# A change to a kernel

A Trainium2 kernel in Tile for eight cores. Each change is traced through the code before it is run; then its result is given, and at the end why.

## The reference

~~~python
import jax, jax.numpy as jnp
from jax import lax
import numpy as np
D_MODEL = 2048
BATCH = 1
SEQ = 256
DEPTH = 1
GLA_HEADS = 4
GLA_KEY_DIM = D_MODEL // 2
GLA_VALUE_DIM = D_MODEL
GLA_HEAD_K = GLA_KEY_DIM // GLA_HEADS
GLA_HEAD_V = GLA_VALUE_DIM // GLA_HEADS
GK_RANK = 16
GATE_LOGIT_NORMALIZER = 16.0
CHUNK = 64
CONV_WIDTH = D_MODEL
CONV_K = 3
FFN_HIDDEN = ((8 * D_MODEL + 3 * 256 - 1) // (3 * 256)) * 256
EPS = 1e-6
IN_SPLITS = [
    GLA_KEY_DIM,
    GLA_KEY_DIM,
    GLA_VALUE_DIM,
    GLA_VALUE_DIM,
    GK_RANK,
    CONV_WIDTH,
    CONV_WIDTH,
    CONV_WIDTH,
    D_MODEL,
    D_MODEL,
]
IN_COLS = int(sum(IN_SPLITS))
SPLIT_IDX = [int(i) for i in np.cumsum(IN_SPLITS)[:-1]]
kernel_name = "hybrid_gla_shortconv_gated_merge"
def rmsnorm(x, w):
    xf = x.astype(jnp.float32)
    y = xf * lax.rsqrt(jnp.mean(xf * xf, axis=-1, keepdims=True) + EPS)
    return (y * w.astype(jnp.float32)).astype(x.dtype)
def gla_chunked(q, k, v, log_g):
    b_, s, h, dk = q.shape
    dv = v.shape[-1]
    n = s // CHUNK
    f32 = jnp.float32
    def chunks(t):
        return t.astype(f32).reshape(b_, n, CHUNK, h, t.shape[-1]).transpose(1, 0, 3, 2, 4)
    qc = chunks(q) * (dk ** -0.5)
    kc = chunks(k)
    vc = chunks(v)
    gc = chunks(log_g)
    bcum = jnp.cumsum(gc, axis=3)
    b_last = bcum[..., -1:, :]
    q_dec = qc * jnp.exp(bcum)
    k_dec = kc * jnp.exp(-bcum)
    k_to_end = kc * jnp.exp(b_last - bcum)
    causal = jnp.tril(jnp.ones((CHUNK, CHUNK), dtype=bool))
    scores = jnp.einsum('nbhik,nbhjk->nbhij', q_dec, k_dec)
    scores = jnp.where(causal, scores, 0.0)
    o_intra = jnp.einsum('nbhij,nbhjv->nbhiv', scores, vc)
    def step(state, inp):
        q_d, k_e, v_n, decay = inp
        o_inter = jnp.einsum('bhik,bhkv->bhiv', q_d, state)
        state = state * decay[:, :, 0, :, None] + jnp.einsum('bhjk,bhjv->bhkv', k_e, v_n)
        return state, o_inter
    state0 = jnp.zeros((b_, h, dk, dv), f32)
    _, o_inter = lax.scan(step, state0, (q_dec, k_to_end, vc, jnp.exp(b_last)))
    o = o_intra + o_inter
    return o.transpose(1, 0, 3, 2, 4).reshape(b_, s, h, dv)
def causal_depthwise_conv(u, w):
    s = u.shape[1]
    up = jnp.pad(u, ((0, 0), (CONV_K - 1, 0), (0, 0)))
    return sum(up[:, j:j + s, :] * w[j] for j in range(CONV_K))
def hybrid_mixer(h, w_in, w_gk_up, b_gk_up, gla_norm_w, conv_w, w_out):
    b_, s, _ = h.shape
    proj = jnp.einsum('bsd,de->bse', h, w_in)
    (q, k, v, g_out, gk_low, gate_b, gate_c, xc, merge_a, merge_b) = jnp.split(proj, SPLIT_IDX, axis=-1)
    gk = jnp.einsum('bsr,rk->bsk', gk_low, w_gk_up) + b_gk_up
    log_g = jax.nn.log_sigmoid(gk.astype(jnp.float32)) / GATE_LOGIT_NORMALIZER
    o = gla_chunked(q.reshape(b_, s, GLA_HEADS, GLA_HEAD_K),
                    k.reshape(b_, s, GLA_HEADS, GLA_HEAD_K),
                    v.reshape(b_, s, GLA_HEADS, GLA_HEAD_V),
                    log_g.reshape(b_, s, GLA_HEADS, GLA_HEAD_K))
    o = rmsnorm(o, gla_norm_w).astype(h.dtype)
    y_a = (o * jax.nn.silu(g_out.reshape(b_, s, GLA_HEADS, GLA_HEAD_V))).reshape(b_, s, GLA_VALUE_DIM)
    y_b = gate_b * causal_depthwise_conv(gate_c * xc, conv_w)
    merged = jax.nn.sigmoid(merge_a) * y_a + jax.nn.sigmoid(merge_b) * y_b
    return jnp.einsum('bse,ed->bsd', merged, w_out)
def swiglu(h, w_gate_up, w_down):
    gu = jnp.einsum('bsd,df->bsf', h, w_gate_up)
    gate, up = jnp.split(gu, [FFN_HIDDEN], axis=-1)
    return jnp.einsum('bsf,fd->bsd', jax.nn.silu(gate) * up, w_down)
def setup_float32(seed: int = 0) -> dict:
    key = jax.random.key(0)
    ks = jax.random.split(key, 12)
    f32 = jnp.float32
    nrm = lambda k, shape, scale: jax.random.normal(k, shape, f32) * scale
    return {
        "x": nrm(ks[0], (BATCH, SEQ, D_MODEL), 1.0),
        "mix_norm_w": 1.0 + nrm(ks[1], (DEPTH, D_MODEL), 0.02),
        "w_in": nrm(ks[2], (DEPTH, D_MODEL, IN_COLS), D_MODEL ** -0.5),
        "w_gk_up": nrm(ks[3], (DEPTH, GK_RANK, GLA_KEY_DIM), GK_RANK ** -0.5),
        "b_gk_up": nrm(ks[4], (DEPTH, GLA_KEY_DIM), 0.1),
        "gla_norm_w": 1.0 + nrm(ks[5], (DEPTH, GLA_HEAD_V), 0.02),
        "conv_w": nrm(ks[6], (DEPTH, CONV_K, CONV_WIDTH), CONV_K ** -0.5),
        "w_out": nrm(ks[7], (DEPTH, D_MODEL, D_MODEL), D_MODEL ** -0.5),
        "ffn_norm_w": 1.0 + nrm(ks[8], (DEPTH, D_MODEL), 0.02),
        "w_gate_up": nrm(ks[9], (DEPTH, D_MODEL, 2 * FFN_HIDDEN), D_MODEL ** -0.5),
        "w_down": nrm(ks[10], (DEPTH, FFN_HIDDEN, D_MODEL), FFN_HIDDEN ** -0.5),
        "final_norm_w": 1.0 + nrm(ks[11], (D_MODEL,), 0.02),
    }
def reference_float32(x, mix_norm_w, w_in, w_gk_up, b_gk_up, gla_norm_w, conv_w, w_out,
              ffn_norm_w, w_gate_up, w_down, final_norm_w):
    h = x
    for l in range(DEPTH):
        h = h + hybrid_mixer(rmsnorm(h, mix_norm_w[l]), w_in[l], w_gk_up[l], b_gk_up[l],
                             gla_norm_w[l], conv_w[l], w_out[l])
        h = h + swiglu(rmsnorm(h, ffn_norm_w[l]), w_gate_up[l], w_down[l])
    return rmsnorm(h, final_norm_w)
_drawn_inputs = setup_float32
def setup_float32(seed=0):
    import zlib
    import numpy as np
    out = dict(_drawn_inputs(seed))
    spreads = {}
    factors = {'b_gk_up': 4.433, 'gla_norm_w': 8.0, 'ffn_norm_w': 4.424, 'final_norm_w': 2.909}
    for name, (base, spread) in spreads.items():
        noise = np.random.default_rng([zlib.crc32(name.encode()), seed]).standard_normal(out[name].shape)
        drawn = base * np.exp(spread * noise) if base else spread * noise
        out[name] = __import__('jax').numpy.asarray(drawn.astype(out[name].dtype))
    for name, factor in factors.items():
        out[name] = (out[name] * factor).astype(out[name].dtype)
    return out
def setup_inputs():
    return {k: jnp.asarray(v).astype(jnp.bfloat16) for k, v in setup_float32(0).items()}
def reference(**inputs):
    out = reference_float32(**{k: v.astype(jnp.float32) for k, v in inputs.items()})
    return jax.tree.map(lambda v: v.astype(jnp.bfloat16), out)
~~~

## The kernel

This version passes the check below. Lines that stand in the diff are not repeated here, as marked.

~~~python
import numpy as np
import concourse.bass as bass
from concourse import mybir
from concourse.masks import make_identity
BF = mybir.dt.bfloat16
F32 = mybir.dt.float32
AF = mybir.ActivationFunctionType
ALU = mybir.AluOpType
ET = mybir.EngineType
EPS = 1e-6
ALL8 = ("core_a", "core_b", "hbm")
def input_shard_spec():
    return {
        "b_gk_up": (None, ("core_a", "core_b")),
        "w_gk_up": (None, None, ("core_a", "core_b")),
        "conv_w": (None, None, ALL8),
        "ffn_norm_w": (None, ALL8),
        "gla_norm_w": (None, "hbm"),
        "final_norm_w": (ALL8,),
        "w_out": (None, None, ALL8),
        "w_down": (None, None, ALL8),
    }
def kernel(tc, ins, outs):
    nc = tc.nc
    out = outs[0]
    x, w_in, w_gu = ins["x"], ins["w_in"], ins["w_gate_up"]
    RG = [list(range(8))]
    mm, act, dve, pool_e, sp = nc.tensor.matmul, nc.scalar.activation, nc.vector, nc.gpsimd, nc.sync
    SYNC = mybir.DependencyInfo(mybir.DependencyClass.Sync, mybir.DependencyReason.DATA)
    sb_cm = tc.sbuf_pool(name="sb", bufs=1)
    ps_cm = tc.psum_pool(name="ps", bufs=1)
    with sb_cm as sb, ps_cm as ps:
        def T(shape, dt, name, tag=None):
            return sb.tile(shape, dt, name=name, tag=tag or name)
        def acc(shape, dt=F32, name="acc"):
            return ps.tile(shape, dt, name=name, tag="acc", bufs=5)
        def sm(shape, dt=F32, name="sm"):
            return ps.tile(shape, dt, name=name, tag="sm", bufs=3)
        scr = T([128, 8, 2, 256], BF, "scr")
        ssr = T([8, 2, 256], BF, "ssr")
        mr0 = T([128, 8, 2, 128], BF, "mr0")
        mr1 = [T([128, 8, 128], BF, f"mr1{b}") for b in range(2)]
# ... lines 43 to 49 stand in the diff
                tc.manual_schedule(engines={ET.PE, ET.Activation, ET.DVE, ET.SP, ET.Pool}):
            sems = list(cc.sems)
            def bcast(dst, src, pat):
                s = sems.pop(0)
# ... lines 54 to 76 stand in the diff
                tiles = []
                for i in range(2):
                    tl = T([128, 8, n], BF, f"{name}{i}")
                    wload(tl[:], kview(w_in, i * 8, (i + 1) * 8, bass.ds(pid * n + col0, n)))
                    tiles.append(tl)
                return lambda k, a=0, b=n: tiles[k // 8][:, k % 8, a:b]
            def group1(name, col0, n):
                tl = T([128, 16, n], BF, name)
# ... lines 85 to 94 stand in the diff
            Wgb = group("wgb", 6160, 256)
            Wma = group1("wma", 12304, 256)
            Wg = group1("wg", 4096, 256)
            wo = [T([128, 8, 256], BF, f"wo{i}", tag=f"wv{i}") for i in range(2)]
# ... lines 99 to 105 stand in the diff
                for s in range(8):
# ... lines 107 to 118 stand in the diff
                    wload(gu1[i][:, :, s_ * 384:s_ * 384 + 320], kview(w_gu, i * 8, i * 8 + 8, bass.ds(pid * 704 + s_ * 5632 + 384, 320)))
            wd = [T([128 if c < 5 else 64, 8, 256], BF, f"wd{c}", tag=["wqk0", "wqk1", "wmb0", "wmb1", "wgb0", "wgb1"][c]) for c in range(6)]
            wdv = ins["w_down"][0, :, :].rearrange("(r f) n -> f r n", r=8)
            for c in range(6):
                n = 128 if c < 5 else 64
                wload(wd[c][:], wdv[c * 128:c * 128 + n, :, :])
            fnw = ins["final_norm_w"]
            wfb = T([128, 256], BF, "wfb")
            wload(wfb[:], fnw[None, :].broadcast(0, 128) if hasattr(fnw[None, :], "broadcast") else fnw[None, :].to_broadcast([128, 256]))
            ident = T([128, 128], BF, "ident")
            make_identity(nc, ident[:])
            epsb = T([128, 1], F32, "epsb")
            pool_e.memset(epsb[:], EPS)
            crow2 = T([12, 128], BF, "crow2")
            wgk = T([16, 256], BF, "wgk")
            ones = T([128, 128], BF, "ones")
            pool_e.memset(ones[:], 1.0)
            pool_e.dma_start(out=wgk[:], in_=ins["w_gk_up"][0, :, :])
            pool_e.dma_start(out=crow2[0:2, :], in_=ins["b_gk_up"][0, :].rearrange("(k p) -> k p", p=128))
            pool_e.dma_start(out=crow2[2:4, :], in_=ins["gla_norm_w"][0, :].rearrange("(k p) -> k p", p=128))
            pool_e.dma_start(out=crow2[4:10, :], in_=ins["conv_w"][0, :, :].rearrange("j (k p) -> (j k) p", p=128))
            pool_e.dma_start(out=crow2[10:12, :], in_=ins["ffn_norm_w"][0, :].rearrange("(k p) -> k p", p=128))
            zeros = T([128, 256], F32, "zeros")
            pool_e.memset(zeros[:], 0.0)
            cps = sm([128, 16], BF, "cps")
            nc.tensor.transpose(cps[:], crow[:, :], ident[0:16, 0:16])
            cw = T([128, 16], F32, "cw")
            dve.tensor_copy(cw[:], cps[:])
            pm = T([8, 128], BF, "pm")
            xT = [T([128, 8, 256], BF, f"xT{h}") for h in range(2)]
            xTn = [T([128, 8, 256], BF, f"xTn{h}") for h in range(2)]
            ss = [[T([128, 1], F32, f"ss{t}{h}") for h in range(2)] for t in range(2)]
            junk = T([128, 1024], BF, "junk")
            junk2 = T([128, 1024], BF, "junk2")
            rs = [T([128, 1], F32, f"rs{t}") for t in range(2)]
            def rstd_of(dst, tmp, a, n):
                act(tmp, a, AF.Ln, scale=1.0 / n, bias=epsb[:])
                act(dst, tmp, AF.Exp, scale=-0.5)
            for h in range(2):
                for t in range(2):
                    tp = acc([128, 8, 128], BF, "tpx")
                    for k in range(8):
                        nc.tensor.transpose(tp[:, k, :], xs[t][h][:, k * 128:(k + 1) * 128], ident[:])
                    if (t, h) != (0, 1):
                        dve.tensor_tensor(xT[h][:, :, t * 128:(t + 1) * 128], tp[:],
                                          cw[:, h * 8:h * 8 + 8, None].to_broadcast([128, 8, 128]), op=ALU.mult)
                    else:
                        for k in range(8):
                            act(xT[h][:, k, t * 128:(t + 1) * 128], tp[:, k, :], AF.Copy, scale=cw[:, 8 + k:9 + k])
            for h in range(2):
                act(junk[:], xs[0][h][:], AF.Square, accum_out=ss[0][h][:])
                dve.scalar_tensor_tensor(junk2[:], xs[1][h][:], 1.0, xs[1][h][:], op0=ALU.mult, op1=ALU.mult,
                                         accum_out=ss[1][h][:])
            dgh = [T([128, 128], BF, f"dgh{t}") for t in range(2)]
            dgl = [T([128, 128], BF, f"dgl{t}") for t in range(2)]
            for t in range(2):
                tmp = T([128, 1], F32, f"rtmp{t}")
                dve.tensor_tensor(tmp[:], ss[t][0][:], ss[t][1][:], op=ALU.add)
                rstd_of(rs[t][:], tmp[:], tmp[:], 2048)
                dve.tensor_scalar(dgh[t][:], ident[:], rs[t][:], None, op0=ALU.mult)
                dve.scalar_tensor_tensor(dgl[t][:], ident[:], rs[t][:], dgh[t][:], op0=ALU.mult, op1=ALU.subtract)
            def xk(k, a=0, b=256):
# ... lines 181 to 214 stand in the diff
            gklT = T([16, 256], BF, "gklT")
            act(gklT[:], gkp[:], AF.Copy)
            cps2 = sm([128, 12], BF, "cps2")
# ... lines 218 to 233 stand in the diff
            for d in range(2):
                act(za[:, d, :], psgk[:, d, :], AF.Abs, bias=cw2[:, d:d + 1])
                dve.tensor_scalar(zm[:, d, :], psgk[:, d, :], cw2[:, d:d + 1], 0.0, op0=ALU.add, op1=ALU.min)
            act(za[:], za[:], AF.Exp, scale=-1.0)
            act(za[:], za[:], AF.Ln, bias=1.0)
            dve.tensor_tensor(zm[:], zm[:], za[:], op=ALU.subtract)
            for d in range(2):
                dve.tensor_tensor_scan(B[:, d, :], zm[:, d, :], zeros[:], 0.0, op0=ALU.add, op1=ALU.add)
            pM = T([128, 2], F32, "pM")
            dve.tensor_scalar(pM[:], B[:, :, 191], 1.0 / 16, None, op0=ALU.mult)
# ... lines 244 to 249 stand in the diff
            Bf = Bc[:].rearrange("p d c f -> p d (c f)")
            act(ek[:], Bf, AF.Exp, scale=-1.0 / 16)
            act(eq[:], Bf, AF.Exp, scale=1.0 / 16)
# ... lines 253 to 264 stand in the diff
                uu = T([128, 256], F32, f"u{b}")
                dve.tensor_tensor(uu[:], p[:], xc[b][:], op=ALU.mult)
                u.append(uu)
            def conv(b):
                c1 = T([128, 256], F32, f"cv{b}")
                w0, w1, w2 = (cw2[:, 4 + 2 * j + b:5 + 2 * j + b] for j in range(3))
                dve.tensor_scalar(c1[:], u[b][:], w2, None, op0=ALU.mult)
                dve.scalar_tensor_tensor(c1[:, 1:], u[b][:, :255], w1, c1[:, 1:], op0=ALU.mult, op1=ALU.add)
                dve.scalar_tensor_tensor(c1[:, 2:], u[b][:, :254], w0, c1[:, 2:], op0=ALU.mult, op1=ALU.add)
                cv.append(c1)
            qd = T([128, 2, 256], BF, "qd")
            kd = T([128, 2, 256], BF, "kd")
            ke = T([128, 2, 128], BF, "ke")
            kr = scr[:, bass.ds(hk, 1), :, :].rearrange("p a b f -> p (a b) f")
            qr = scr[:, bass.ds(hd, 1), :, :].rearrange("p a b f -> p (a b) f")
            dve.tensor_tensor(kd[:], kr, ek[:], op=ALU.mult)
            dve.scalar_tensor_tensor(qd[:], qr, 1.0 / 16, eq[:], op0=ALU.mult, op1=ALU.mult)
            dve.tensor_tensor(ke[:], kr[:, :, 0:128], ee[:], op=ALU.mult)
            tmb = []
            def mb_mm(b):
                p = colmm(Wmb, b * 128, name="pmb")
                tt = T([128, 256], F32, f"tmb{b}", tag=["x01", "x10"][b])
                act(tt[:], p[:], AF.Copy)
                tmb.append(tt)
            mb_mm(0)
            psc = sm([128, 384], F32, "psc")
            for j, (kt, ks, qs) in enumerate(((kd, 0, 0), (kd, 128, 128), (ke, 0, 128))):
                for d in range(2):
                    mm(psc[:, j * 128:(j + 1) * 128], lhsT=kt[:, d, ks:ks + 128], rhs=qd[:, d, qs:qs + 128],
                       start=(d == 0), stop=(d == 1))
            S = T([128, 384], BF, "S")
            dve.tensor_copy(S[:], psc[:])
            S2 = T([128, 2, 128], BF, "S2")
            pool_e.affine_select(S2[:], S[:, 0:256].rearrange("p (a f) -> p a f", a=2), pattern=[[0, 2], [1, 128]],
                                 compare_op=ALU.is_ge, fill=0.0, base=0, channel_multiplier=-1)
            conv(0)
            conv(1)
            mb_mm(1)
            pso = sm([128, 2, 256], F32, "pso")
            for b in range(2):
                bs = slice(b * 128, b * 128 + 128)
                mm(pso[:, b, 0:128], lhsT=vt[0][:, bs], rhs=S2[:, 0, :], start=True, stop=True)
                mm(pso[:, b, 128:256], lhsT=vt[0][:, bs], rhs=S[:, 256:384], start=True, stop=False)
                mm(pso[:, b, 128:256], lhsT=vt[1][:, bs], rhs=S2[:, 1, :], start=False, stop=True)
            sqo = T([128, 2, 256], BF, "sqo", tag="qk")
            act(sqo[:], pso[:], AF.Square)
            osb = T([128, 2, 256], F32, "osb", tag="junk")
# ... lines 312 to 322 stand in the diff
                    sss = T([1, 2, 256], BF, "sss")
# ... lines 324 to 329 stand in the diff
                prs = sm([128, 256], F32, "prs")
                for a in range(2):
                    mm(prs[:], lhsT=pm[:], rhs=ssr[:, a, :], start=(a == 0), stop=(a == 1))
                ro = T([128, 256], F32, "ro", tag="rb")
                rstd_of(ro[:], ro[:], prs[:], 512)
                nc.scalar.preload_act_table_set("silu_and_others")
                for b in range(2):
                    act(tmb[b][:], tmb[b][:], AF.Tanh, scale=0.5)
                for b in range(2):
                    y = T([128, 256], F32, f"ya{b}", tag=f"xc{b}")
                    dve.scalar_tensor_tensor(y[:], osb[:, b, :], cw2[:, 2 + b:3 + b], ro[:], op0=ALU.mult, op1=ALU.mult)
                    ya.append(y)
            mg0 = T([128, 2, 128], BF, "mg0")
            mg1 = [T([128, 128], BF, f"mg1{b}") for b in range(2)]
            def ma_act(b, t, p):
                ta = T([128, 128], F32, f"ta{b}{t}", tag=f"ta{b}")
                act(ta[:], p[:], AF.Tanh, scale=0.5)
                return ta
            def g_mm(b, t):
                p = colmm(Wg, b * 128, t0=t * 128, t1=t * 128 + 128, name="pg")
                sg = T([128, 128], F32, f"sg{b}{t}", tag=f"sg{b}")
                act(sg[:], p[:], AF.Silu)
                return sg
            def merge(b, t, ta, sg, dst):
# ... lines 354 to 368 stand in the diff
                sg = g_mm(b, 1)
                merge(b, 1, ta, sg, mg1[b][:])
                bcast(mr1[b][:], mg1[b][:], "R p f -> S p R f")
            nc.scalar.preload_act_table_set("natural_log_exp_and_others")
            pxo = sm([128, 2, 256], BF, "pxo")
            for t in range(2):
                for b in range(2):
                    nc.tensor.transpose(pxo[:, b, t * 128:(t + 1) * 128], xo[:, t, b * 128:(b + 1) * 128], ident[:])
            xoT = T([128, 2, 256], F32, "xoT", tag="junk2")
            dve.tensor_copy(xoT[:], pxo[:])
            xwT = T([128, 2, 256], F32, "xwT", tag="za")
            wf5 = T([128, 2], F32, "wf5")
            dve.tensor_scalar(wf5[:], cw2[:, 10:12], 0.5, None, op0=ALU.mult)
            for b in range(2):
                dve.tensor_scalar(xwT[:, b, :], xoT[:, b, :], cw2[:, 10 + b:11 + b], None, op0=ALU.mult)
            hs = [T([128, 2, 128], BF, f"hs{t}") for t in range(2)]
            h1 = [T([128, 2, 128], F32, f"h1{t}", tag=["qd", "kd"][t]) for t in range(2)]
            ab = [T([128, 2, 128], BF, f"ab{t}") for t in range(2)]
            hsq = [T([128, 2, 128], BF, f"hsq{t}") for t in range(2)]
            def wout_mm(p, t, db, bs, first, last):
                n = 0
                for b in bs:
                    for r in range(8):
                        rhs = mr0[:, r, b, :] if t == 0 else mr1[b][:, r, :]
                        mm(p[:], lhsT=wo[r // 4][:, (r * 2 + b) % 8, db * 128:db * 128 + 128], rhs=rhs,
                           start=(first and n == 0), stop=(last and n == 8 * len(bs) - 1))
# ... lines 395 to 401 stand in the diff
                bcast(hr[:, t], hs[t][:], "R p b f -> S p R b f")
                act(hsq[t][:], h1[t][:], AF.Square)
            ph = [acc([128, 128], F32, f"ph{b}") for b in range(2)]
            for db in range(2):
                wout_mm(ph[db], 0, db, (0, 1), True, True)
                wout_evac(0, db, ph[db])
            wout_post(0)
            ph1 = [acc([128, 128], F32, f"ph{b}") for b in range(2)]
            for db in range(2):
                wout_mm(ph1[db], 1, db, (0,), True, False)
            for db in range(2):
                wout_mm(ph1[db], 1, db, (1,), False, True)
                wout_evac(1, db, ph1[db])
            wout_post(1)
            hss = [T([1, 2, 128], BF, f"hss{t}") for t in range(2)]
            def hsum(t):
                p = sm([1, 128], F32, "phs")
                for b in range(2):
                    mm(p[:], lhsT=ones[:, 0:1], rhs=hsq[t][:, b, :], start=(b == 0), stop=(b == 1))
                act(hss[t][:, 0, :], p[:], AF.Copy)
                dve.tensor_tensor(hss[t][:, 1, :], p[:], hss[t][:, 0, :], op=ALU.subtract)
                bcast(hsr[t][:].rearrange("r a f -> r (a f)"), hss[t][:].rearrange("r a f -> r (a f)"), "R p f -> S (R p) f")
            hsum(0)
            hsum(1)
            h1n = [T([128, 256], F32, f"h1n{t}", tag=f"u{t}") for t in range(2)]
            rhx = T([128, 2, 129], F32, "rhx")
            rt = [rhx[:, t, 128:129] for t in range(2)]
            def hnat(t):
                p = sm([128, 256], BF, "phn")
                for db in range(2):
                    nc.tensor.transpose(p[:, db * 128:(db + 1) * 128], ab[t][:, db, :], ident[:])
                dve.tensor_tensor(h1n[t][:], p[:], xo[:, t, :], op=ALU.add)
            def hrstd(t):
                p = sm([128, 132], F32, "prh")
                for a in range(2):
                    mm(p[:, 0:128], lhsT=ones[0:8, :], rhs=hsr[t][:, a, :], start=(a == 0), stop=(a == 1))
                for a in range(2):
                    mm(p[:, 128:129], lhsT=hsr[t][:, a, :], rhs=ones[0:8, 0:1], start=(a == 0), stop=(a == 1))
                rstd_of(rhx[:, t, :], rhx[:, t, :], p[:, 0:129], 2048)
                if t == 1:
                    nc.scalar.preload_act_table_set("silu_and_others")
            def gw(c, k):
                return gp0[k // 8][:, k % 8, c * 128:c * 128 + 128] if c < 3 else gu1[k // 8][:, k % 8, (c - 3) * 128:(c - 2) * 128]
            def uw(c, k):
                return up0[k // 8][:, k % 8, c * 128:c * 128 + 128] if c < 3 else gu1[k // 8][:, k % 8, 384 + (c - 3) * 128:384 + (c - 2) * 128]
            def gu_mm(p, wf, sl):
                for k in range(16):
                    if sl is None:
                        mm(p[:], lhsT=wf(k), rhs=hr[:, :, k // 2, k % 2, :], start=(k == 0), stop=(k == 15))
                    else:
                        mm(p[:, sl * 128:(sl + 1) * 128], lhsT=wf(k), rhs=hr[:, sl, k // 2, k % 2, :],
                           start=(k == 0), stop=(k == 15))
            aT = [T([128 if c < 5 else 64, 256], BF, f"aT{c}", tag=f"aT{c % 3}") for c in range(6)]
            def glu(c, pg, pu):
                n = 128 if c < 5 else 64
                gt = T([128, 256], F32, f"gt{c}", tag=["eq", "ek"][c % 2])
                dve.tensor_tensor(gt[:n, :].rearrange("p (t f) -> p t f", t=2), pg.rearrange("p (t f) -> p t f", t=2),
                                  rhx[:n, :, 0:128], op=ALU.mult)
                act(gt[:n, :], gt[:n, :], AF.Silu)
                dve.tensor_tensor(aT[c][:], gt[:n, :], pu, op=ALU.mult)
                bcast(ar[c][:], aT[c][:], "R p f -> S p R f")
            pgs = [acc([128, 256], F32, "pgg") for c in range(3)]
            for c in range(3):
                gu_mm(pgs[c], lambda k: gw(c, k), 0)
            hrstd(0)
            hnat(0)
            for c in range(3):
                gu_mm(pgs[c], lambda k: gw(c, k), 1)
            hrstd(1)
            hnat(1)
            for c in range(3):
                pu = acc([128, 256], F32, "puu")
                gu_mm(pu, lambda k: uw(c, k), None)
                glu(c, pgs[c][:], pu[:])
            for i in range(2):
                pool_e.tensor_copy(gu1[i][:, :, 320:384], gu1[i][:, :, 640:704])
            for c in range(3, 5):
                pg = acc([128, 256], F32, "pgg")
                pu = acc([128, 256], F32, "puu")
                gu_mm(pg, lambda k: gw(c, k), None)
                gu_mm(pu, lambda k: uw(c, k), None)
                glu(c, pg[:], pu[:])
            pm5 = acc([128, 256], F32, "pm5")
# ... lines 485 to 518 stand in the diff
~~~

## The check

Each version is built for the chip and then run in the instruction-level simulator with its race detector on. The run must end, and the outputs must be finite and agree with the reference within bounds. A version can fail by a data race, a semaphore race, a deadlock, NaN or inf, wrong values, a read of memory that it has not written, or a refusal by the build. The simulator fills memory that was never written with NaN and refuses most reads of bytes that still belong to an earlier tile. Tile gives a tile its slot at its first write; tiles of one tag take their slots in the order in which the code first writes them, while other ready work may be reordered; a deadlock over slots is found when the kernel is built.

## Change 1, to the kernel above

~~~diff
--- before.py
+++ after.py
@@ -43,7 +43,7 @@
         hr = T([128, 2, 8, 2, 128], BF, "hr")
         hsr = [T([8, 2, 128], BF, f"hsr{t}") for t in range(2)]
         ar = [T([128 if c < 5 else 64, 8, 256], BF, f"ar{c}") for c in range(6)]
-        fr = [T([128, 8, 260], BF, f"fr{t}") for t in range(2)]
+        fr = [T([128, 8, 258], BF, f"fr{t}") for t in range(2)]
         shared = [scr, ssr, mr0, *mr1, hr, *hsr, *ar, *fr]
         NS = 18
         with tc.collective(replica_groups=RG, shared_outs=[s[:] for s in shared], sems=NS) as cc, \
@@ -54,23 +54,30 @@
                 inc = cc.remote_dma_broadcast_einops(dst, src, remote_sem=s, repeat=pat)
                 cc.wait_inc(s, inc, acquire=[dst])
             xs = [[T([128, 1024], BF, f"x{t}{h}") for h in range(2)] for t in range(2)]
+            crow = T([16, 128], BF, "crow")
+            nc.scalar.dma_start(out=crow[:], in_=ins["mix_norm_w"][0, :].rearrange("(k p) -> k p", p=128))
             for h in range(2):
                 for t in range(2):
-                    nc.scalar.dma_start(out=xs[t][h][:], in_=x[0, t * 128:(t + 1) * 128, h * 1024:(h + 1) * 1024])
+                    (sp if h == 0 else nc.scalar).dma_start(out=xs[t][h][:], in_=x[0, t * 128:(t + 1) * 128, h * 1024:(h + 1) * 1024])
             nc.scalar.preload_act_table_set("natural_log_exp_and_others")
-            crow = T([16, 128], BF, "crow")
-            sp.dma_start(out=crow[:], in_=ins["mix_norm_w"][0, :].rearrange("(k p) -> k p", p=128))
             pid = sp.partition_id()
             vpid = dve.partition_id()
             hd = dve.snap(vpid // 2)
             hk = dve.snap(vpid // 2 + 4)
             chain = []
-            def wload(dst, src, depth=3):
+            def wload(dst, src, depth=3, paced=True):
                 d = sp.dma_start(out=dst, in_=src)
-                if len(chain) >= depth:
-                    tc.add_manual_dep(d.ins, chain[-depth], SYNC, reason="pace")
-                chain.append(d.ins.name)
-                return d
+                if paced:
+                    if len(chain) >= depth:
+                        tc.add_manual_dep(d.ins, chain[-depth], SYNC, reason="pace")
+                    chain.append(d.ins.name)
+                return d.ins
+            held = {}
+            def hold(key, ins_):
+                held.setdefault(key, []).append(ins_)
+            def release(key, after):
+                for i_ in held.pop(key, []):
+                    tc.add_manual_dep(i_, after.ins.name, SYNC, reason="hold")
             def kview(w, k0, k1, col):
                 return w[0, k0 * 128:k1 * 128, col].rearrange("(p k) n -> p k n" if False else "(k p) n -> p k n", p=128)
             def group(name, col0, n):
@@ -85,10 +92,15 @@
                 for i in range(2):
                     wload(tl[:, i * 8:i * 8 + 8, :], kview(w_in, i * 8, (i + 1) * 8, bass.ds(pid * n + col0, n)))
                 return lambda k, a=0, b=n: tl[:, k, a:b]
-            wgkl = T([128, 16, 16], BF, "wgkl")
-            Wv = group("wv", 2048, 256)
-            wload(wgkl[:], kview(w_in, 0, 16, slice(6144, 6160)))
-            Wqk = group("wqk", 0, 256)
+            wqk = [T([128, 8, 256], BF, f"wqk{i}") for i in range(2)]
+            for i in range(4):
+                wload(wqk[i // 2][:, (i % 2) * 4:(i % 2) * 4 + 4, :], kview(w_in, i * 4, i * 4 + 4, bass.ds(pid * 256, 256)))
+            def Wqk(k, a, b):
+                return wqk[k // 8][:, k % 8, a:b]
+            wv = [T([128, 8, 272], BF, f"wv{i}") for i in range(2)]
+            for i in range(2):
+                wload(wv[i][:, :, 256:272], kview(w_in, i * 8, i * 8 + 8, slice(6144, 6160)), paced=False)
+                wload(wv[i][:, :, 0:256], kview(w_in, i * 8, i * 8 + 8, bass.ds(pid * 256 + 2048, 256)))
             Wxc = group("wxc", 10256, 256)
             Wgc = group("wgc", 8208, 256)
             Wmb = group("wmb", 14352, 256)
@@ -99,7 +111,7 @@
             for i in range(2):
                 wload(wo[i][:], kview(ins["w_out"], i * 8, i * 8 + 8, slice(0, 256)))
             xo = T([128, 2, 256], BF, "xo")
-            wload(xo[:], x[0, :, bass.ds(pid * 256, 256)].rearrange("(t p) n -> p t n", p=128))
+            wload(xo[:], x[0, :, bass.ds(pid * 256, 256)].rearrange("(t p) n -> p t n", p=128), paced=False)
             pmf = T([8, 128], F32, "pmf")
             pm_np = np.zeros((8, 8, 128), np.float32)
             for r in range(8):
@@ -107,12 +119,18 @@
                     if r // 2 == s // 2:
                         pm_np[r, s, :] = 1.0
             pm_d = nc.inline_tensor(pm_np)
-            wload(pmf[:], pm_d[bass.ds(pid, 1), :, :].rearrange("a s n -> (a s) n"))
+            wload(pmf[:], pm_d[bass.ds(pid, 1), :, :].rearrange("a s n -> (a s) n"), paced=False)
             gp0 = [T([128, 8, 384], BF, f"gp0{i}", tag=f"wxc{i}") for i in range(2)]
             up0 = [T([128, 8, 384], BF, f"up0{i}", tag=f"wgc{i}") for i in range(2)]
-            for base, tl in ((0, gp0), (5632, up0)):
-                for i in range(2):
-                    wload(tl[i][:], kview(w_gu, i * 8, i * 8 + 8, bass.ds(pid * 704 + base, 384)))
+            for i in range(2):
+                d = wload(gp0[i][:], kview(w_gu, i * 8, i * 8 + 8, bass.ds(pid * 704, 384)))
+                if i == 1:
+                    hold("mr0", d)
+            for i in range(4):
+                d = wload(up0[i // 2][:, (i % 2) * 4:(i % 2) * 4 + 4, :],
+                          kview(w_gu, i * 4, i * 4 + 4, bass.ds(pid * 704 + 5632, 384)))
+                if i < 2:
+                    hold(f"hr{i}", d)
             gu1 = [T([128, 8, 704], BF, f"gu1{i}", tag=["wma", "wg"][i]) for i in range(2)]
             for s_ in range(2):
                 for i in range(2):
@@ -181,34 +199,50 @@
                 return xTn[k // 8][:, k % 8, a:b]
             def xr(k, a=0, b=256):
                 return xT[k // 8][:, k % 8, a:b]
-            psv = [acc([128, 256], F32, f"psv{t}") for t in range(2)]
-            for h in range(2):
-                for t in range(2):
-                    for k in range(h * 8, h * 8 + 8):
-                        mm(psv[t][:], lhsT=xr(k, t * 128, t * 128 + 128), rhs=Wv(k), start=(k == 0), stop=(k == 15))
-            psg = sm([128, 2, 16], F32, "psg")
-            for t in range(2):
-                for k in range(16):
-                    mm(psg[:, t, :], lhsT=xr(k, t * 128, t * 128 + 128), rhs=wgkl[:, k, :], start=(k == 0), stop=(k == 15))
-            vt = []
-            gkl = T([128, 2, 16], BF, "gkl")
-            for t in range(2):
-                v = T([128, 256], BF, f"v{t}")
-                act(v[:], psv[t][:], AF.Copy, scale=rs[t][:])
-                vt.append(v)
-                dve.tensor_scalar(gkl[:, t, :], psg[:, t, :], rs[t][:], None, op0=ALU.mult)
             def colmm(W, a, n=128, t0=0, t1=256, name="pc", xf=None, evac=None):
                 p = acc([128, t1 - t0], F32, name)
                 for k in range(16):
                     mm(p[:n, :], lhsT=W(k, a, a + n), rhs=(xf or xk)(k, t0, t1), start=(k == 0), stop=(k == 15))
                 return p
+            pqk = [acc([128, 256], F32, f"pqk{b}") for b in range(2)]
+            for i in range(4):
+                for b in range(2):
+                    for k in range(i * 4, i * 4 + 4):
+                        mm(pqk[b][:], lhsT=Wqk(k, b * 128, b * 128 + 128), rhs=xr(k), start=(k == 0), stop=(k == 15))
+            psv = [acc([128, 272], F32, f"psv{t}") for t in range(2)]
+            for h in range(2):
+                for t in range(2):
+                    for k in range(h * 8, h * 8 + 8):
+                        mm(psv[t][:], lhsT=xr(k, t * 128, t * 128 + 128), rhs=wv[h][:, k % 8, :], start=(k == 0), stop=(k == 15))
             rbp = sm([128, 256], F32, "rbp")
             for t in range(2):
                 mm(rbp[:, t * 128:(t + 1) * 128], lhsT=ones[:], rhs=dgh[t][:], start=True, stop=False)
                 mm(rbp[:, t * 128:(t + 1) * 128], lhsT=ones[:], rhs=dgl[t][:], start=False, stop=True)
             rb = T([128, 256], F32, "rb")
             act(rb[:], rbp[:], AF.Copy)
+            qk = T([128, 2, 256], BF, "qk")
+            for b in range(2):
+                dve.tensor_tensor(qk[:, b, :], pqk[b][:], rb[:], op=ALU.mult)
+            bcast(scr[:], qk[:], "R p b f -> S p R b f")
             pool_e.tensor_tensor(xTn[1][:], xT[1][:], rb[:, None, :].to_broadcast([128, 8, 256]), op=ALU.mult)
+            gkl = T([128, 2, 16], BF, "gkl")
+            vt = []
+            for t in range(2):
+                act(gkl[:, t, :], psv[t][:, 256:272], AF.Copy, scale=rs[t][:])
+            for t in range(2):
+                v = T([128, 256], BF, f"v{t}")
+                act(v[:], psv[t][:, 0:256], AF.Copy, scale=rs[t][:])
+                vt.append(v)
+            dve.tensor_tensor(xTn[0][:], xT[0][:], rb[:, None, :].to_broadcast([128, 8, 256]), op=ALU.mult)
+            xc = []
+            def xc_mm(b):
+                p = colmm(Wxc, b * 128, name="pxc", xf=xr)
+                tt = T([128, 256], F32, f"xc{b}")
+                dve.tensor_tensor(tt[:], p[:], rb[:], op=ALU.mult)
+                xc.append(tt)
+            pxc0 = acc([128, 256], F32, "pxc")
+            for k in range(8):
+                mm(pxc0[:], lhsT=Wxc(k, 0, 128), rhs=xr(k), start=(k == 0), stop=False)
             gkp = sm([16, 256], BF, "gkp")
             for t in range(2):
                 nc.tensor.transpose(gkp[:, t * 128:(t + 1) * 128], gkl[:, t, :], ident[:])
@@ -218,16 +252,11 @@
             nc.tensor.transpose(cps2[:], crow2[:, :], ident[0:12, 0:12])
             cw2 = T([128, 12], F32, "cw2")
             act(cw2[:], cps2[:], AF.Copy)
-            dve.tensor_tensor(xTn[0][:], xT[0][:], rb[:, None, :].to_broadcast([128, 8, 256]), op=ALU.mult)
-            qk = T([128, 2, 256], BF, "qk")
-            for b in range(2):
-                p = colmm(Wqk, b * 128, name="pqk", xf=xr)
-                dve.tensor_tensor(qk[:, b, :], p[:], rb[:], op=ALU.mult)
-                if b == 0:
-                    psgk = sm([128, 2, 256], F32, "psgk")
-                    for d in range(2):
-                        mm(psgk[:, d, :], lhsT=wgk[:, d * 128:(d + 1) * 128], rhs=gklT[:], start=True, stop=True)
-            bcast(scr[:], qk[:], "R p b f -> S p R b f")
+            for k in range(8, 16):
+                mm(pxc0[:], lhsT=Wxc(k, 0, 128), rhs=xr(k), start=False, stop=(k == 15))
+            psgk = sm([128, 2, 256], F32, "psgk")
+            for d in range(2):
+                mm(psgk[:, d, :], lhsT=wgk[:, d * 128:(d + 1) * 128], rhs=gklT[:], start=True, stop=True)
             za = T([128, 2, 256], F32, "za")
             zm = T([128, 2, 256], F32, "zm")
             B = T([128, 2, 256], F32, "B")
@@ -244,6 +273,10 @@
             Bc = T([128, 2, 2, 128], F32, "Bc", tag="zm")
             Bv = B[:].rearrange("p d (c f) -> p d c f", c=2)
             dve.tensor_tensor(Bc[:], Bv, Bv[:, :, :, 63:64].to_broadcast([128, 2, 2, 128]), op=ALU.subtract)
+            tt = T([128, 256], F32, "xc0")
+            dve.tensor_tensor(tt[:], pxc0[:], rb[:], op=ALU.mult)
+            xc.append(tt)
+            xc_mm(1)
             eq = T([128, 2, 256], F32, "eq")
             ek = T([128, 2, 256], F32, "ek")
             ee = T([128, 2, 128], F32, "ee")
@@ -253,12 +286,6 @@
             for d in range(2):
                 act(ee[:, d, :], B[:, d, 0:128], AF.Exp, scale=-1.0 / 16, bias=pM[:, d:d + 1])
             u = []
-            xc = []
-            for b in range(2):
-                p = colmm(Wxc, b * 128, name="pxc", xf=xr)
-                tt = T([128, 256], F32, f"xc{b}")
-                dve.tensor_tensor(tt[:], p[:], rb[:], op=ALU.mult)
-                xc.append(tt)
             cv = []
             for b in range(2):
                 p = colmm(Wgc, b * 128, name="pgc")
@@ -312,11 +339,11 @@
             act(osb[:], pso[:], AF.Copy)
             yb = []
             for b in range(2):
-                p = colmm(Wgb, b * 128, name="pgb")
-                y = T([128, 256], F32, f"yb{b}", tag=["x11", "x00"][b])
-                dve.tensor_tensor(y[:], p[:], cv[b][:], op=ALU.mult)
-                yb.append(y)
-                if b == 0:
+                p = acc([128, 256], F32, "pgb")
+                for k in range(16):
+                    mm(p[:], lhsT=Wgb(k, b * 128, b * 128 + 128), rhs=xk(k), start=(k == 0), stop=(k == 15))
+                    if b or k != 10:
+                        continue
                     pss = sm([1, 256], F32, "pss")
                     for bb in range(2):
                         mm(pss[:], lhsT=ones[:, 0:1], rhs=sqo[:, bb, :], start=(bb == 0), stop=(bb == 1))
@@ -324,6 +351,9 @@
                     act(sss[:, 0, :], pss[:], AF.Copy)
                     dve.tensor_tensor(sss[:, 1, :], pss[:], sss[:, 0, :], op=ALU.subtract)
                     bcast(ssr[:].rearrange("r a f -> r (a f)"), sss[:].rearrange("r a f -> r (a f)"), "R p f -> S (R p) f")
+                y = T([128, 256], F32, f"yb{b}", tag=["x11", "x00"][b])
+                dve.tensor_tensor(y[:], p[:], cv[b][:], op=ALU.mult)
+                yb.append(y)
             dve.tensor_copy(pm[:], pmf[:])
             ya = []
             def gla_norm():
@@ -354,15 +384,17 @@
                 tsl = slice(t * 128, t * 128 + 128)
                 dve.scalar_tensor_tensor(ta[:], ta[:], 1.0, ya[b][:, tsl], op0=ALU.add, op1=ALU.mult)
                 dve.tensor_tensor(ta[:], ta[:], sg[:], op=ALU.mult)
-                dve.tensor_tensor(dst, ta[:], yb[b][:, tsl], op=ALU.add)
-            pma = [colmm(Wma, b * 128, t0=0, t1=128, name="pma") for b in range(2)]
+                return dve.tensor_tensor(dst, ta[:], yb[b][:, tsl], op=ALU.add)
+            pma = [colmm(Wma, 0, t0=0, t1=128, name="pma")]
             gla_norm()
+            pma.append(colmm(Wma, 128, t0=0, t1=128, name="pma"))
             tas = [ma_act(b, 0, pma[b]) for b in range(2)]
             for b in range(2):
                 dve.scalar_tensor_tensor(yb[b][:], tmb[b][:], 1.0, yb[b][:], op0=ALU.add, op1=ALU.mult)
             for b in range(2):
                 sg = g_mm(b, 0)
-                merge(b, 0, tas[b], sg, mg0[:, b, :])
+                last = merge(b, 0, tas[b], sg, mg0[:, b, :])
+            release("mr0", last)
             bcast(mr0[:], mg0[:], "R p b f -> S p R b f")
             for b in range(2):
                 ta = ma_act(b, 1, colmm(Wma, b * 128, t0=128, t1=256, name="pma"))
@@ -395,7 +427,9 @@
                         n += 1
             def wout_evac(t, db, p):
                 tsl = slice(t * 128, t * 128 + 128)
-                dve.scalar_tensor_tensor(hs[t][:, db, :], p[:], wf5[:, db:db + 1], xwT[:, db, tsl], op0=ALU.mult, op1=ALU.add)
+                d = dve.scalar_tensor_tensor(hs[t][:, db, :], p[:], wf5[:, db:db + 1], xwT[:, db, tsl], op0=ALU.mult, op1=ALU.add)
+                if db == 1:
+                    release(f"hr{t}", d)
                 act(ab[t][:, db, :], p[:], AF.Copy, scale=0.5)
                 dve.scalar_tensor_tensor(h1[t][:, db, :], p[:], 0.5, xoT[:, db, tsl], op0=ALU.mult, op1=ALU.add)
             def wout_post(t):
@@ -485,34 +519,37 @@
             gu_mm(pm5, lambda k: gu1[k // 8][:, k % 8, 256:384], None)
             glu(5, pm5[0:64, :], pm5[64:128, :])
             nc.scalar.preload_act_table_set("natural_log_exp_and_others")
-            for t in range(2):
-                p = acc([128, 256], F32, f"pd{t}")
+            NF = 258
+            def down_mm(t, n0, n1, name):
+                p = acc([128, n1 - n0], F32, name)
                 for c in range(6):
                     for r in range(8):
-                        mm(p[:], lhsT=ar[c][:, r, t * 128:(t + 1) * 128], rhs=wd[c][:, r, :],
+                        mm(p[:], lhsT=ar[c][:, r, t * 128:(t + 1) * 128], rhs=wd[c][:, r, n0:n1],
                            start=(c == 0 and r == 0), stop=(c == 5 and r == 7))
-                h2 = T([128, 256], F32, f"h2{t}", tag=f"cv{t}")
-                dve.scalar_tensor_tensor(h2[:], p[:], rt[t], h1n[t][:], op0=ALU.mult, op1=ALU.add)
-                fs = T([128, 260], BF, f"fs{t}")
-                s2 = T([128, 1], F32, f"s2{t}")
-                j3 = T([128, 256], BF, f"j3{t}", tag=["S", "S2"][t])
-                act(j3[:], h2[:], AF.Square, accum_out=s2[:])
-                dve.tensor_tensor(fs[:, 0:256], h2[:], wfb[:], op=ALU.mult)
-                dve.tensor_copy(fs[:, 256:257], s2[:])
-                dve.tensor_tensor(fs[:, 257:258], s2[:], fs[:, 256:257], op=ALU.subtract)
-                dve.memset(fs[:, 258:260], 0.0)
-                bcast(fr[t][:], fs[:], "R p f -> S p R f")
-            for t in range(2):
-                fsum = T([128, 1], F32, f"fsum{t}")
-                dve.tensor_reduce(fsum[:], fr[t][:, :, 256:258], axis=mybir.AxisListType.XY, op=ALU.add)
+                return p
+            h2 = [T([128, 256], F32, f"h2{t}", tag=f"cv{t}") for t in range(2)]
+            fs = [T([128, NF], BF, f"fs{t}") for t in range(2)]
+            def down_evac(t, p, n0, n1, s2):
+                j3 = T([128, 256], BF, f"j3{t}{n0}", tag=["S", "S2"][t])
+                dve.scalar_tensor_tensor(h2[t][:, n0:n1], p[:], rt[t], h1n[t][:, n0:n1], op0=ALU.mult, op1=ALU.add)
+                act(j3[:, n0:n1], h2[t][:, n0:n1], AF.Square, accum_out=s2)
+                dve.tensor_tensor(fs[t][:, n0:n1], h2[t][:, n0:n1], wfb[:, n0:n1], op=ALU.mult)
+            def final(t, fsum, src):
                 rf = T([128, 1], F32, f"rf{t}")
                 rstd_of(rf[:], fsum[:], fsum[:], 2048)
-                ots = [T([128, 4, 256], BF, f"ot{t}{h}", tag=["junk", "junk2"][h]) for h in range(2)]
-                for hf in range(2):
-                    rsl = slice(hf * 4, hf * 4 + 4)
-                    if hf == 0:
-                        dve.tensor_scalar(ots[hf][:], fr[t][:, rsl, 0:256], rf[:], None, op0=ALU.mult)
-                    else:
-                        act(ots[hf][:], fr[t][:, rsl, 0:256], AF.Copy, scale=rf[:])
-                    sp.dma_start(out=out[0, t * 128:(t + 1) * 128, hf * 1024:(hf + 1) * 1024],
-                                 in_=ots[hf][:].rearrange("p r f -> p (r f)"))
+                ot = T([128, 8, 256], BF, f"ot{t}", tag=["wma", "wg"][t])
+                dve.tensor_scalar(ot[:, 0:4, :], src(0, 4), rf[:], None, op0=ALU.mult)
+                sp.dma_start(out=out[0, t * 128:(t + 1) * 128, 0:1024], in_=ot[:, 0:4, :].rearrange("p r f -> p (r f)"))
+                dve.tensor_scalar(ot[:, 4:8, :], src(4, 8), rf[:], None, op0=ALU.mult)
+                nc.scalar.dma_start(out=out[0, t * 128:(t + 1) * 128, 1024:2048], in_=ot[:, 4:8, :].rearrange("p r f -> p (r f)"))
+            p0 = down_mm(0, 0, 256, "pd0")
+            down_evac(0, p0, 0, 256, fs[0][:, 256:258].bitcast(F32))
+            bcast(fr[0][:], fs[0][:], "R p f -> S p R f")
+            p1 = down_mm(1, 0, 256, "pd1")
+            fsum = [T([128, 1], F32, f"fsum{t}") for t in range(2)]
+            dve.tensor_reduce(fsum[0][:], fr[0][:, :, 256:258].bitcast(F32), axis=mybir.AxisListType.XY, op=ALU.add)
+            final(0, fsum[0], lambda a, b: fr[0][:, a:b, 0:256])
+            down_evac(1, p1, 0, 256, fs[1][:, 256:258].bitcast(F32))
+            bcast(fr[1][:], fs[1][:], "R p f -> S p R f")
+            dve.tensor_reduce(fsum[1][:], fr[1][:, :, 256:258].bitcast(F32), axis=mybir.AxisListType.XY, op=ALU.add)
+            final(1, fsum[1], lambda a, b: fr[1][:, a:b, 0:256])
~~~

### Trace

1. Diff, in order.
   - `fr` shrinks from 260 to 258 columns.
   - `crow` moves to the ACT queue; the h=0 halves of `xs` move to SP.
   - `wload` gains `paced` and returns the instruction; `hold`/`release` are new.
   - `wgkl` goes. `wqk` loads in four pieces, and `wv` widens to 272 columns.
   - `xo` and `pmf` become unpaced.
   - `gp0[1]` is held on "mr0"; two quarters of `up0`, the halves of `up0[0]`, are held on "hr0" and "hr1".
   - The projections are reordered: `pqk`, `psv` [128,272], `rbp`, an earlier `scr` broadcast, and a split `pxc0`.
   - `xc` moves before `eq`; `pss` goes inside the `pgb` loop; the second `pma` moves after `gla_norm`.
   - `merge` returns its last instruction, and releases are attached.
   - The tail is rewritten: `s2` lives in `fs[:, 256:258].bitcast(F32)`, `ot` takes tags wma/wg, and one output half goes through ACT.

2. Operands of the hold helpers. `wload` returns `d.ins`, `hold` stores it, and `release` calls `tc.add_manual_dep(i_, after.ins.name, SYNC...)`. Pacing uses the same argument order: the waiter, then the name waited on. `merge` now has `return dve.tensor_tensor(...)`, and `wout_evac` keeps `d`, so both have `.ins`. The types agree.

3. Does the hold on `gp0[1]` deadlock SP? The DMA waits for the last `merge(1, 0, ...)`, which comes later in the program, and SP issues nothing after it meanwhile. That merge needs `Wma`, `Wg`, `Wgb`, `Wgc`, `Wxc`, `Wmb`, `wqk`, `wv`, `pmf` and `x`, all issued on SP or ACT before `gp0`. `cw2`, `wgk` and `ones` come from Pool. No operand of the merge comes from a load queued behind `gp0[1]`.

4. Could the broadcasts themselves sit on SP behind the held load? The issuing engine is inside the collective's helper and is not printed. In the earlier code `gu1` has tags wma and wg, so its SP load waits for the t=1 readers of `Wma` and `Wg`. Those follow `mm(prs[:], ... rhs=ssr...)` on the in-order PE, and `prs` needs the `scr` and `ssr` broadcasts. If broadcasts were queued on SP in program order, that version would already stall. It passes, so the same helper is not blocked by a waiting SP load.

5. The holds "hr0" and "hr1". `up0` quarter 0 waits for `wout_evac(0, 1)` and quarter 1 for `wout_evac(1, 1)`. These read `ph`, `wf5`, `xwT`, `wo`, `mr0` and `mr1`. `wo` and `xo` are queued before `gp0`. The first `uw` read comes after both evacuations. `gu1`, `wd` and `wfb` queue behind and are first read later still. Pacing refers only to earlier DMAs, so the graph has no cycle here.

6. PSUM tag "acc", five slots. The four `tpx` take slots 0 to 3, `pqk0` takes 4, `pqk1` 0, `psv0` 1, `psv1` 2, `pxc0` 3. Each reused slot waits only for a `tpx` evacuation. `xc_mm(1)` then needs slot 4 from `pqk0`, read by the `qk` multiply. That multiply needs `rb`, whose `rbp` matmuls precede `pxc0` on PE. [128,272] F32 is 1088 bytes, inside a 2 KiB bank. No wait points forward on PE.

7. Tag "sm", three slots. The order is `cps`, `rbp`, `gkp`, `cps2`, `psgk`, `psc`. `cps2` follows the `cw` copy, `psgk` follows the `rb` copy, and `psc` follows the `gklT` copy of `gkp`. All those readers depend only on earlier PE work.

8. Do interleaved groups clear each other's bits? `pqk[0]` and `pqk[1]` alternate every four k, with start only at k=0. By the Trainium skill's PSUM page a first matmul clears bits over its own bank and quadrants, and two live tiles here hold separate banks. `pxc0` pauses after k=7 for `gkp` and `cps2`, in other banks, and resumes with `start=False`. `pgb` b=0 pauses after k=10 for `pss`, also another bank. The sums survive.

9. Widened `wv`. Columns 256:272 come from w_in 6144:6160 and columns 0:256 from `pid * 256 + 2048`; together they fill the tile. At h=0, k=0 the rhs is `wv[0][:, 0, :]`; at h=1, k=8 it is `wv[1][:, 0, :]`; at k=15 it is `wv[1][:, 7, :]`. `gkl` reads 256:272 with scale `rs`, `v` reads 0:256. The 512 bytes added equal the 512 removed with `wgkl`. `wo` still shares tags wv0/wv1 and fits.

10. `wqk` piece i=3 writes `wqk[1][:, 4:8]` from k rows 12..15; the read uses `wqk[k // 8][:, k % 8]`. Indices match, and `wd` fits the slot at the same size.

11. Earlier `scr` broadcast. `qk` is written for both b before `bcast`, and it remains the first broadcast, so the semaphore order is kept: scr, ssr, mr0, two mr1, two hr, two hsr, six ar, two fr make 17 of 18. The Pool multiply into `xTn[1]` now follows it but feeds nothing `qk` needs. `sqo` reuses tag qk and, as its first write, waits for the send to finish reading.

12. `xc`: `xc0` is written from `pxc0` times `rb`, appended, then `xc_mm(1)` appends `xc1`. The `u` loop reads `xc[b]` afterwards. The removed `xc = []` does not reset anything because the list is created earlier. `rb`'s tag is retaken by `ro` only later.

13. `pss` at b=0, k=10 reads `sqo`, written by ACT from `pso`, whose matmuls precede on PE. `ssr` is sent once. `pma[1]` after `gla_norm` is appended before `ma_act` indexes it.

14. Tail layout. A 258-column BF row is 516 bytes, a multiple of 4; column 256 starts at byte 512. The F32 view of `fr` is [128, 8, 1] with step 129 words, so all eight ranks are read aligned. `accum_out` and the reduction are F32. ACT fills bytes 512..515, DVE fills columns 0:256, so every broadcast byte is written, and the padding memset is not needed.

15. Does carrying F32 halves as BF16 damage them? The low half can have a NaN bit pattern as bf16. The only operation on it as BF is the broadcast's copy, same dtype on both sides, and arithmetic uses the bitcast view. A plain DMA copy moves bytes. Whether the simulator tests copied words for NaN by declared dtype is not printed; the Trainium skill does not say. No arithmetic operand shows NaN, but this is the least certain place.

16. `ot{t}` takes tag wma or wg after `gu1`, 4096 bytes in a larger slot. The slot is freed by the last `gu1` matmuls, which precede `glu(5)` and the down projection. `ot[:, 0:4]` and `ot[:, 4:8]` are disjoint, each DMA following its own DVE write. The DVE waits for `fr[0]` before `down_evac(1)`, but every core sends `fr[0]` before that wait, so no core waits on another's second half.

17. `j3` writes `S`/`S2` slots at 512 bytes, after their readers. `h2` is indexed by t with columns 0:256, and `rt[t]`, `h1n[t]` stand from `hrstd` and `hnat`.

18. Weighing: no order, slot, value or shape fault follows from the printed lines. The riskiest new accesses are the held SP loads, closed by the earlier `gu1` wait on later compute, and the bitcast statistic, closed by the aligned 516-byte row and same-dtype copy. The version is expected to pass, with a residue of doubt for a NaN test on the bf16 halves.

Verdict before the run: it passes the check (chance of passing: 77 in 100).

### Result

The version produced NaN or inf.

~~~text
concourse.bass_interp.WorkerFailure: Worker process crashed during simulation: 4 (exit code 1), 6 (exit code 1), 7 (exit code 1)
Worker 4 raised bass_rust.NonfiniteError: fs0_1251 has 1 nan elements, 0.0030281007751937986%
(The other workers' errors are in this exception's `raised`, and on stderr.)
~~~

## Trying a fix

Step 15 located this: worker 4's `fs0_1251` has 1 NaN among 128 x 258 = 33024 BF elements, the reported 0.003028%. One half of a partition's F32 square sum is a bf16 NaN pattern. `fs[1]` shares the slip; value halves, high plus remainder, cure both within 258 columns.

~~~diff
--- before.py
+++ after.py
@@ -530,4 +530,5 @@
             h2 = [T([128, 256], F32, f"h2{t}", tag=f"cv{t}") for t in range(2)]
             fs = [T([128, NF], BF, f"fs{t}") for t in range(2)]
+            s2s = [T([128, 1], F32, f"s2{t}") for t in range(2)]
             def down_evac(t, p, n0, n1, s2):
                 j3 = T([128, 256], BF, f"j3{t}{n0}", tag=["S", "S2"][t])
@@ -535,4 +536,6 @@
                 act(j3[:, n0:n1], h2[t][:, n0:n1], AF.Square, accum_out=s2)
                 dve.tensor_tensor(fs[t][:, n0:n1], h2[t][:, n0:n1], wfb[:, n0:n1], op=ALU.mult)
+                dve.tensor_copy(fs[t][:, 256:257], s2)
+                dve.tensor_tensor(fs[t][:, 257:258], s2, fs[t][:, 256:257], op=ALU.subtract)
             def final(t, fsum, src):
                 rf = T([128, 1], F32, f"rf{t}")
@@ -544,12 +547,12 @@
                 nc.scalar.dma_start(out=out[0, t * 128:(t + 1) * 128, 1024:2048], in_=ot[:, 4:8, :].rearrange("p r f -> p (r f)"))
             p0 = down_mm(0, 0, 256, "pd0")
-            down_evac(0, p0, 0, 256, fs[0][:, 256:258].bitcast(F32))
+            down_evac(0, p0, 0, 256, s2s[0][:])
             bcast(fr[0][:], fs[0][:], "R p f -> S p R f")
             p1 = down_mm(1, 0, 256, "pd1")
             fsum = [T([128, 1], F32, f"fsum{t}") for t in range(2)]
-            dve.tensor_reduce(fsum[0][:], fr[0][:, :, 256:258].bitcast(F32), axis=mybir.AxisListType.XY, op=ALU.add)
+            dve.tensor_reduce(fsum[0][:], fr[0][:, :, 256:258], axis=mybir.AxisListType.XY, op=ALU.add)
             final(0, fsum[0], lambda a, b: fr[0][:, a:b, 0:256])
-            down_evac(1, p1, 0, 256, fs[1][:, 256:258].bitcast(F32))
+            down_evac(1, p1, 0, 256, s2s[1][:])
             bcast(fr[1][:], fs[1][:], "R p f -> S p R f")
-            dve.tensor_reduce(fsum[1][:], fr[1][:, :, 256:258].bitcast(F32), axis=mybir.AxisListType.XY, op=ALU.add)
+            dve.tensor_reduce(fsum[1][:], fr[1][:, :, 256:258], axis=mybir.AxisListType.XY, op=ALU.add)
             final(1, fsum[1], lambda a, b: fr[1][:, a:b, 0:256])
~~~

Both statistic columns become finite bf16 values, and every column of `fs` is still written before its broadcast. The reduction adds 16 values per partition, as in the version that passed. Two [128, 1] F32 tiles return, a small space cost that the first kernel also carried alongside wider `fs` and `fr`. The remaining risk is a fault in the new tail that the crash hid. Chance of passing: 91 in 100.

The patched version passed the check.

The run bears out the bf16 reading of the raw sum's halves; the patched version was not run on a chip. The patch cures the fault: both `fs` tiles and both reductions are mended, so no printed place keeps a bitcast. It gives up that part of the change, the exact fp32 sum written straight into `fs`, and brings back a copy and a subtract on DVE per tile. The 258 columns stay.

## Why change 1 failed

The rule that decides the case comes from the message: data is tested for NaN in the dtype of the view through which it is read, here bf16. The upper half of a finite fp32 sum reads as an ordinary bf16. The lower half is arbitrary mantissa bits, a NaN whenever eight of them are all ones above a nonzero rest. Before the change, `tensor_copy` and `subtract` kept both columns real bf16 numbers. Which instruction read the tile is not named; likely it was the broadcast.

On a chip the same-dtype push moves the bytes and the reduction reads them as F32, so only the checker objects.

The trace in hindsight. Step 15 reached the place and left it open. It had noted that "The low half can have a NaN bit pattern as bf16", yet settled the matter only for arithmetic operands and did not estimate the odds.

The printed code shows 128 fp32 sums per tile, two tiles per core and eight cores, or 2048 lower halves. At about 1 in 256 each, that is about eight NaN patterns, so at least one was nearly certain. The check lists NaN or inf as a failure, and each broadcast reads `fs` with no bitcast, so as BF. The removed pair, `dve.tensor_copy(fs[:, 256:257], s2[:])` and the `subtract` after it, was the clue.

Step 14 checked alignment, the F32 views and written bytes, not what the halves spell as bf16. Step 18 treated the aligned row and the same-dtype copy as closing the risk. The patched version changes neither the aligned row nor the copy's dtype; what it changes is the values that the two columns hold.

To carry over. When a change stores fp32 bits in a bf16 tile through a bitcast, ask whether the lower halves can spell a bf16 NaN or inf where the tile is read in its declared dtype, and multiply the odds by the number of values.
